# A change to a kernel

A Trainium2 kernel in raw Bass. Each change is traced through the code before it is run; then its result is given, and at the end why.

## The inputs

From the reference program:

~~~python
D_MODEL = 1024
BATCH = 1
SEQ = 512
DEPTH = 1
N_META = 16
N_HEADS = 16
HEAD_DIM = 64
D_ATTN = N_HEADS * HEAD_DIM
D_CONV = D_MODEL
CONV_WIDTH = 31
D_FF = 4 * D_MODEL
Q_BLOCK = 128
RMS_EPS = 1e-6
LN_EPS = 1e-5
PART_SIZES = [D_ATTN, D_ATTN, D_ATTN, N_HEADS, 2 * D_CONV, D_MODEL, D_MODEL]
PART_OFFSETS = [int(o) for o in np.cumsum([0] + PART_SIZES)]
N_IN = PART_OFFSETS[-1]
kernel_name = "fox_conformer_parallel_gated_hybrid"
_drawn_inputs = setup_inputs
def setup_inputs(seed: int = 0) -> dict:
    key = jax.random.key(seed)
    ks = jax.random.split(key, 20)
    nrm = lambda k, shape, fan_in: jax.random.normal(k, shape, jnp.float32) * (fan_in ** -0.5)
    gain = lambda k, shape: 1.0 + 0.02 * jax.random.normal(k, shape, jnp.float32)
    small = lambda k, shape: 0.02 * jax.random.normal(k, shape, jnp.float32)
    return {
        "x": jax.random.normal(ks[0], (BATCH, SEQ, D_MODEL), jnp.float32),
        "meta_tokens": jax.random.normal(ks[1], (N_META, D_MODEL), jnp.float32),
        "norm_mix_gain": gain(ks[2], (DEPTH, D_MODEL)),
        "w_in": nrm(ks[3], (DEPTH, D_MODEL, N_IN), D_MODEL),
        "b_forget": jax.random.uniform(ks[4], (DEPTH, N_HEADS), jnp.float32, 1.0, 6.0),
        "w_attn_out": nrm(ks[5], (DEPTH, D_ATTN, D_MODEL), D_ATTN),
        "b_glu": small(ks[6], (DEPTH, 2 * D_CONV)),
        "conv_dw_w": nrm(ks[7], (DEPTH, CONV_WIDTH, D_CONV), CONV_WIDTH),
        "conv_dw_b": small(ks[8], (DEPTH, D_CONV)),
        "conv_ln_gain": gain(ks[9], (DEPTH, D_CONV)),
        "conv_ln_bias": small(ks[10], (DEPTH, D_CONV)),
        "w_conv_out": nrm(ks[11], (DEPTH, D_CONV, D_MODEL), D_CONV),
        "b_conv_out": small(ks[12], (DEPTH, D_MODEL)),
        "w_out": nrm(ks[13], (DEPTH, D_MODEL, D_MODEL), D_MODEL),
        "norm_mlp_gain": gain(ks[14], (DEPTH, D_MODEL)),
        "w_mlp_up": nrm(ks[15], (DEPTH, D_MODEL, D_FF), D_MODEL),
        "w_mlp_down": nrm(ks[16], (DEPTH, D_FF, D_MODEL), D_FF),
        "final_norm_gain": gain(ks[17], (D_MODEL,)),
    }
def setup_inputs(seed=0):
    import zlib
    import numpy as np
    out = dict(_drawn_inputs(seed))
    spreads = {}
    factors = {'norm_mix_gain': 5.721,
     'b_glu': 7.921,
     'conv_dw_b': 14.712,
     'conv_ln_gain': 27.247,
     'conv_ln_bias': 27.649,
     'b_conv_out': 19.56,
     'norm_mlp_gain': 8.851,
     'final_norm_gain': 8.203}
    for name, (base, spread) in spreads.items():
        noise = np.random.default_rng([zlib.crc32(name.encode()), seed]).standard_normal(out[name].shape)
        drawn = base * np.exp(spread * noise) if base else spread * noise
        out[name] = __import__('jax').numpy.asarray(drawn.astype(out[name].dtype))
    for name, factor in factors.items():
        out[name] = (out[name] * factor).astype(out[name].dtype)
    return out
~~~

## The kernel

This version passes the check below. Parts that the changes do not touch are left out, as marked.

~~~python
from contextlib import ExitStack
import concourse.bass as bass
from concourse import mybir
F32 = mybir.dt.float32
F32R = mybir.dt.float32r
ALU = mybir.AluOpType
ACT = mybir.ActivationFunctionType
AX_X = mybir.AxisListType.X
P = 128
D = 1024
KT = D // P
NT = 512
META = 16
T = NT + META
H = 16
HD = 64
PAIRS = H // 2
QT = NT // P
TAPS = 31
HALF = T // 2
FF = 4 * D
BLOCKS = FF // D
RMS_EPS = 1e-6
LN_EPS = 1e-5
MASKED = 1.0e30
O_Q, O_K, O_V, O_F = 0, D, 2 * D, 3 * D
O_GLU = O_F + H
O_GA = O_GLU + 2 * D
O_GC = O_GA + D
PAD = TAPS - 1 - META
UW = PAD + T
# ... lines 32 to 38 stand in the diff
RAW = 4
SPLIT = 2
KT5 = QT + 1
VT = KT5 * P
SHORT_AT, LONG_AT = 0, 4 * P
FIRST_CELL = (0, 2, 0, 4)
CELLS = 9
N_F = 0
N_GLU = 1
N_PAIR = N_GLU + 2 * KT
N_GC = N_PAIR + 4 * PAIRS
N_AO = N_GC + KT
N_CO = N_AO + KT
# ... lines 52 to 62 left out
def build(nc, x, meta_tokens, norm_mix_gain, w_in, b_forget, w_attn_out, b_glu, conv_dw_w, conv_dw_b,
# ... lines 64 to 66 left out
    with ExitStack() as ctx:
        def sb(name, shape, dt=F32):
            return ctx.enter_context(nc.sbuf_tensor(name, shape, dt))
        def sem(name):
            return ctx.enter_context(nc.semaphore(name))
# ... lines 72 to 74 left out
        mid_hi = sb("mid_hi", [P, KT * NT], F32R)
        mid_lo = sb("mid_lo", [P, KT * NT], F32R)
        cv = sb("cv", [P, KT * NT])
        ga = sb("ga", [P, KT * NT])
        in_hi = sb("in_hi", [P, KT * T], F32R)
        in_lo = sb("in_lo", [P, KT * T], F32R)
        with ExitStack() as pairs_only:
            k_a, k_b, q_a, q_b = (pairs_only.enter_context(nc.sbuf_tensor(name, [P, 2, 2, width], F32R))
                                  for name, width in (("k_a", T), ("k_b", T), ("q_a", NT), ("q_b", NT)))
            pt_hi, pt_lo = (pairs_only.enter_context(nc.sbuf_tensor(name, [P, CELLS * P], F32R))
                            for name in ("pt_hi", "pt_lo"))
            v_hl = pairs_only.enter_context(nc.sbuf_tensor("v_hl", [P, KT5, 2, P], F32R))
        res = sb("res", [P, KT * NT])
        bc = sb("bc", [P, 2, NT])
        junk = sb("junk", [P, D])
        mean_w = sb("mean_w", [P, P])
        forget = sb("forget", [P, 3, 544])
# ... lines 92 to 115 left out
        pj = ctx.enter_context(nc.psum_tensor("pj", [P, 2, 1024], F32))
# ... lines 117 to 120 left out
        pV = pj[:, :, :].rearrange("p a b -> p (a b)")[:, 512:512 + VT]
# ... lines 122 to 136 left out
        pads = prob[:, :].rearrange("p (a b) -> p a b", b=P)
# ... lines 138 to 148 left out
        def count(k, it=None, per=0):
            return k if it is None else it * per + k
        def wait(eng, signal, k, it=None, per=0):
            if it is None and k <= 0:
                return
            assert k > 0
            eng.wait_ge(signal, count(k, it, per))
        def par(row, m):
            return prm[:, ds(m * NR + row, 1)]
        def feat(buf, m):
            return buf[:, ds(m * NT, NT)]
        def feat_in(buf, m):
            return buf[:, ds(m * NT, NT)]
        def conv_gate(m):
            return u[:, ds(m * UW, NT)]
        AT = 512 - HALF
        def prod(c, width=NT):
            if width == T:
                return pj[:, c % 2, AT:AT + T]
            return pj[:, 0, 0:NT] if c % 2 == 0 else pj[:, 1, 512:512 + NT]
# ... lines 169 to 189 left out
        s_mm = sem("s_mm")
        s_ev = sem("s_ev")
        s_vev = sem("s_vev")
        s_gev = sem("s_gev")
        s_qh = sem("s_qh")
        s_kh = sem("s_kh")
        s_dup = sem("s_dup")
        s_ql = sem("s_ql")
        s_kl = sem("s_kl")
# ... lines 199 to 216 left out
        s_f = sem("s_f")
        s_decw = sem("s_decw")
# ... lines 219 to 222 left out
        s_conv = sem("s_conv")
# ... lines 224 to 231 left out
        s_pads = sem("s_pads")
        s_pv = sem("s_pv")
        s_vT = sem("s_vT")
        s_vh = sem("s_vh")
        s_vl = sem("s_vl")
# ... lines 237 to 329 left out
        def _(pool):
# ... lines 331 to 340 left out
            for r0, rows, src in ((0, TAPS, conv_dw_w[0]), (R_BGV, 2, b_glu[0].rearrange("(a d) -> a d", d=D)),
                                  (R_CB, 1, conv_dw_b), (R_LG, 1, conv_ln_gain), (R_LB, 1, conv_ln_bias),
                                  (R_CO, 1, b_conv_out), (R_G2, 1, norm_mlp_gain)):
                pool.dma_start(prow[r0:r0 + rows, :], src).then_inc(s_par, 16)
            pool.dma_start(bf[:, :], b_forget.rearrange("a h -> h a")).then_inc(s_bf, 16)
            pool.wait_ge(s_f, 9)
            for part in range(2):
                pool.dma_start(decay_dram[part, :].rearrange("(h t) -> h t", t=T),
                               dec_rows[part]).then_inc(s_decw, 16)
            pool.wait_ge(s_decw, 32)
            def rows_back(pair, slot):
                pool.dma_start(k_b[HD:HD + 2, slot, :, :].rearrange("p h t -> p (h t)"),
                               decay_dram[:, ds(pair * (2 * T), 2 * T)]).then_inc(s_dec[slot], 16)
# ... lines 354 to 356 left out
            def add_conv(m, it=None):
                wait(pool, s_conv, KT * (TAPS_EARLY + TAPS_MID) + TAPS_LATE * (m + 1), it, 2 * TAPS_LATE)
                wait(pool, s_csum, m + 1, it, 2)
                nc.gpsimd.tensor_tensor(conv_sum[:, :], conv_sum[:, :], feat(cv, count(m, it, 2)), ALU.add).then_inc(s_csum, 1)
# ... lines 361 to 366 left out
            pool.wait_ge(s_S, 8 * PAIRS)
# ... lines 368 to 375 left out
        def _(act):
            A = nc.scalar.activation
            def high(c, it=None, per=4):
                wait(act, s_raw[c % RAW], 16 * (c // RAW + 1), it, 16 * per // RAW)
                wait(act, s_mm, c - SPLIT + 1, it, per)
                A(w_hi[:, c % SPLIT, :], raw[:, c % RAW, :], ACT.Copy).then_inc(s_hi, 1)
# ... lines 382 to 385 left out
            def token_root(i, t):
# ... lines 387 to 392 left out
                A(sd[0:n, t:t + 1], ss[0:n, t:t + 1], ACT.Sqrt, bias=eps_rms[0:n, :], scale=1.0 / D).then_inc(s_sd, 1)
            def in_high(i, t):
                act.wait_ge(s_xT, i + 1)
                A(in_cols(in_hi, t), in_psum(t), ACT.Copy).then_inc(s_inhi, 1)
            for i, t in enumerate(ORDER):
# ... lines 398 to 400 left out
                if i == 3:
                    high(0)
# ... lines 403 to 405 left out
            high(1)
            act.wait_ge(s_pT, 1)
            A(prm[:, :], pO7[:, 0:KT * NR], ACT.Copy).then_inc(s_sig, 1)
            act.wait_ge(s_sig, 1)
            high(2)
            act.wait_ge(s_f, 2)
            A(f_e, f_e, ACT.Abs).then_inc(s_f, 1)
            act.wait_ge(s_f, 3)
            A(f_e, f_e, ACT.Exp, scale=-1.0).then_inc(s_f, 1)
            act.wait_ge(s_f, 4)
            A(f_e, f_e, ACT.Ln, bias=ones[0:H, 0:1]).then_inc(s_f, 1)
            with act.Fori(0, KT // 2) as it:
                for j in range(2):
                    m = it * 2 + j
                    act.wait_ge(s_mm, it * 4 + (N_GLU + 2 * j + 1))
                    act.wait_ge(s_u, it * 2 + (j + 1))
                    A(vT[:, 0:T], prod(N_GLU + 2 * j, T), ACT.Sigmoid, bias=par(R_BGS, m)).then_inc(s_sig, 1)
                    high(N_GLU + 2 * j + 2, it)
                    high(N_GLU + 2 * j + 3, it)
            act.wait_ge(s_f, 7)
            A(dec_rows[0], f_m, ACT.Copy).then_inc(s_f, 1)
            def exponential(s, k, it=None):
                U = 8 * k + s
                wait(act, s_max, U + 1, it, 16)
                nk = META + P * (s % QT + 1)
                A(probs(s % QT, 0, nk), probs(s % QT, 0, nk), ACT.Exp, bias=nmax[:, s:s + 1], scale=-1.0,
                  accum_out=rsum[:, s:s + 1]).then_inc(s_exp, 1)
            def normalise(s, k, it=None):
                U = 8 * k + s
                wait(act, s_rinv, U + 1, it, 16)
                nk = META + P * (s % QT + 1)
                A(probs(s % QT, 0, nk), probs(s % QT, 0, nk), ACT.Copy, scale=rinv[:, s:s + 1]).then_inc(s_pn, 1)
            def probs_high(s, k, it=None):
                U = 8 * k + s
                h, q = divmod(s, QT)
                wait(act, s_T, U + 1, it, 16)
                wait(act, s_pv, 4 * k + 2 * h + q // 2, it, 8)
                A(cells(pt_hi, q), turned(q), ACT.Copy).then_inc(s_pth, 1)
            def out_copy(h, k, it=None):
                wait(act, s_pv, 4 * k + 2 * h + 2, it, 8)
                if h == 0:
                    wait(act, s_olo, k, it, 2)
                A(o_sb[h * HD:(h + 1) * HD, :], pO7[HD:P, :], ACT.Copy).then_inc(s_oa, 1)
# ... lines 449 to 502 stand in the diff
            with act.Fori(0, PAIRS // 2 - 1) as it:
# ... lines 504 to 526 stand in the diff
                        A(bc[:, 0, :], pS[:, 0:NT], ACT.Copy).then_inc(s_mus, 1)
                    if k > PAIRS and 3 <= s <= 6:
                        for m in (2 * s - 6, 2 * s - 5):
                            act.wait_ge(s_xc, m + 1)
                            wait(act, s_sqsum, m)
                            A(scratch(m), feat(cv, m), ACT.Square).then_inc(s_sq, 1)
            act.wait_ge(s_var, 1)
            A(bc[:, 1, :], pS[:, NT:2 * NT], ACT.Sqrt, bias=eps_ln[:, :]).then_inc(s_lsd, 1)
            act.wait_ge(s_mm, N_AO)
            A(conv_gate(KT - 1), prod(N_AO - 1), ACT.Copy).then_inc(s_ev, 1)
            act.wait_ge(s_ev, 2)
            def conv_high(m):
                act.wait_ge(s_s, m + 1)
                A(feat_in(in_hi, m), feat(cv, m), ACT.Copy).then_inc(s_chi, 1)
            for m in range(KT):
                if m != 1:
                    high(N_AO + m + 1)
                A(feat(ga, m), feat(ga, m), ACT.Sigmoid).then_inc(s_gas, 1)
                if m == 0:
                    high(N_AO + 2)
                act.wait_ge(s_t, m + 1)
                A(pT[:, m % 2, :], feat(cv, m), ACT.Identity, bias=par(R_LB, m), scale=par(R_LG, m)).then_inc(s_y, 1)
                A(scratch(m), feat(cv, m), ACT.Sigmoid, bias=par(R_LB, m), scale=par(R_LG, m)).then_inc(s_y, 1)
                A(conv_gate(m), conv_gate(m), ACT.Sigmoid).then_inc(s_gcs, 1)
# ... lines 551 to 553 left out
            with act.Fori(0, KT // 4) as it:
                for j in range(4):
                    m = it * 4 + j
                    high(N_CO + j + 1, it)
                    act.wait_ge(s_mix, m + 1)
                    A(feat(mid_hi, m), feat(ga, m), ACT.Copy).then_inc(s_mhi, 1)
            for m in range(KT):
                high(N_WO + m + 1)
                act.wait_ge(s_rT, m + 1)
                A(feat(res, m), pT6 if m % 2 == 0 else pO7, ACT.Copy).then_inc(s_res, 1)
                act.wait_ge(s_ev, N_WO + m - N_AO + 3)
                wait(act, s_hacc, m)
                A(scratch(m), feat(res, m), ACT.Square).then_inc(s_hsq, 1)
                A(feat_in(in_hi, m), feat(res, m), ACT.Copy, scale=par(R_G2, m)).then_inc(s_ghi, 1)
            def mlp(k, it=None, last=False):
                for j in range(KT):
                    c = N_MLP + 2 * KT * k + j
                    if not (k == 0 and j == 1):
                        high(c + 1, it, 2 * KT)
                    if k == 0 and j == 0:
                        act.wait_ge(s_hsum, 1)
                        A(bc[:, 0, :], pS[:, 0:NT], ACT.Sqrt, bias=eps_rms[:, :]).then_inc(s_hsd, 1)
                        high(c + 2)
# ... lines 577 to 579 left out
                    A(feat(mid_hi, j), scratch(j), ACT.Copy).then_inc(s_fhi, 1)
                for j in range(KT):
                    c = N_MLP + 2 * KT * k + KT + j
                    if c + 1 < N_ALL:
                        high(c + 1, it, 2 * KT)
# ... lines 585 to 588 left out
            for t in range(QT):
                act.wait_ge(s_yT, t + 1)
                wait(act, s_yss, t)
                A(junk[:, 0:D], y_psum(t), ACT.Square, accum_out=ss[:, t:t + 1]).then_inc(s_yss, 1)
                act.wait_ge(s_yss, t + 1)
                A(sd[:, t:t + 1], ss[:, t:t + 1], ACT.Sqrt, bias=eps_rms[:, :], scale=1.0 / D).then_inc(s_ysd, 1)
        @block.vector
        def _(dve):
            V = nc.vector
            def low(c, it=None, per=4):
                wait(dve, s_hi, c + 1, it, per)
                V.tensor_tensor(w_lo[:, c % SPLIT, :], raw[:, c % RAW, :], w_hi[:, c % SPLIT, :].bitcast(F32),
# ... lines 601 to 606 stand in the diff
                n = P if t < QT else META
                dve.wait_ge(s_sd, i + 2)
                V.reciprocal(rstd[0:n, t:t + 1], sd[0:n, t:t + 1]).then_inc(s_rstd, 1)
                dve.wait_ge(s_rstd, i + 1)
                V.scalar_tensor_tensor(out=xs_tok[:, t, :] if t < QT else xs_meta,
                                       in0=x_tok[:, t, :] if t < QT else x_meta, scalar=rstd[0:n, t:t + 1],
                                       in1=gain_in[0:n, :], op0=ALU.mult, op1=ALU.mult).then_inc(s_xs, 1)
            def in_low(i, t):
                dve.wait_ge(s_inhi, i + 1)
                V.tensor_tensor(in_cols(in_lo, t), in_psum(t), in_cols(in_hi, t).bitcast(F32),
                                ALU.subtract).then_inc(s_inlo, 1)
            for i, t in enumerate(ORDER):
# ... lines 619 to 621 left out
                if i == 3:
                    low(0)
# ... lines 624 to 626 left out
            low(1)
# ... lines 628 to 630 left out
            dve.wait_ge(s_mm, N_F + 1)
            dve.wait_ge(s_bf, 16)
            V.tensor_scalar(f_e, prod(N_F, T)[0:H, :], bf[:, :], None, ALU.add).then_inc(s_f, 1)
            V.tensor_scalar(f_m, prod(N_F, T)[0:H, :], bf[:, :], 0.0, ALU.add, ALU.min).then_inc(s_f, 1)
            low(2)
            dve.wait_ge(s_f, 5)
            V.tensor_tensor(f_l, f_e, f_m, ALU.subtract).then_inc(s_f, 1)
            dve.wait_ge(s_f, 6)
            dve.wait_ge(s_one, 1)
            V.tensor_tensor_scan(f_m, f_one, f_l, 0.0, ALU.mult, ALU.add).then_inc(s_f, 1)
            def tap(j, m, done):
                dst = feat(cv, m)
                src = u[:, ds(m * UW + j, NT)]
                if j == 0:
                    V.tensor_scalar(dst, src, par(0, m), par(R_CB, m), ALU.mult, ALU.add).then_inc(s_conv, 1)
                else:
                    dve.wait_ge(s_conv, done)
                    V.scalar_tensor_tensor(out=dst, in0=src, scalar=par(j, m), in1=dst, op0=ALU.mult,
                                           op1=ALU.add).then_inc(s_conv, 1)
            with dve.Fori(0, KT // 2) as it:
                for jj in range(2):
                    m = it * 2 + jj
                    g = N_GLU + 2 * jj
                    low(g + 2, it)
                    dve.wait_ge(s_mm, it * 4 + (g + 2))
                    dve.wait_ge(s_sig, it * 2 + (jj + 2))
                    V.scalar_tensor_tensor(out=u[:, ds(m * UW + PAD, T)], in0=prod(g + 1, T), scalar=par(R_BGV, m),
                                           in1=vT[:, 0:T], op0=ALU.add, op1=ALU.mult).then_inc(s_u, 1)
                    dve.wait_ge(s_u, it * 2 + (jj + 2))
                    for j in range(TAPS_EARLY):
                        if j == 3:
                            low(g + 3, it)
# ... lines 663 to 671 stand in the diff
                wait(dve, s_S, U + 1)
                wait(dve, s_T, U - 1)
                V.tensor_tensor_reduce(probs(s % QT, 0, nk), scores(s % QT), mask[:, T - nk:T], 1.0, 3.0e38,
                                       ALU.add, ALU.min, nmax[:, s:s + 1]).then_inc(s_max, 1)
            def sum_reciprocal(s, k):
                U = 8 * k + s
                wait(dve, s_exp, U + 1)
                V.reciprocal(rinv[:, s:s + 1], rsum[:, s:s + 1]).then_inc(s_rinv, 1)
            def probs_low(s, k):
                q = s % QT
                wait(dve, s_pth, 8 * k + s + 1)
                V.tensor_tensor(cells(pt_lo, q), turned(q), cells(pt_hi, q).bitcast(F32),
                                ALU.subtract).then_inc(s_ptl, 1)
            def out_add(h, k):
                wait(dve, s_oa, 2 * k + h + 1)
                o = o_sb[h * HD:(h + 1) * HD, :]
                V.tensor_tensor(o, pO7[0:HD, :], o, ALU.add).then_inc(s_ob, 1)
            def out_low(k):
                wait(dve, s_ohi, k + 1)
                V.tensor_tensor(feat(mid_lo, k), o_sb[:, :], feat(mid_hi, k).bitcast(F32),
                                ALU.subtract).then_inc(s_olo, 1)
# ... lines 693 to 749 stand in the diff
                    V.tensor_tensor(feat(cv, m), feat(cv, m), bc[:, 0, :], ALU.subtract).then_inc(s_xc, 1)
                for m in {5: (SQ_POOL,), 6: range(SQ_POOL + 1, KT)}.get(s, ()):
                    dve.wait_ge(s_sq, m + 1)
                    dve.wait_ge(s_sqsum, m + 1)
                    V.tensor_tensor(sq_sum, sq_sum, scratch(m), ALU.add).then_inc(s_sqsum, 1)
            low(N_AO + 1)
            dve.wait_ge(s_lsd, 1)
            V.reciprocal(bc[:, 1, :], bc[:, 1, :]).then_inc(s_lr, 1)
            dve.wait_ge(s_lr, 1)
            def silu(m):
                dve.wait_ge(s_y, 2 * m + 2)
                V.tensor_tensor(feat(cv, m), pT[:, m % 2, :], scratch(m), ALU.mult).then_inc(s_s, 1)
                dve.wait_ge(s_chi, m + 1)
                V.tensor_tensor(feat_in(in_lo, m), feat(cv, m), feat_in(in_hi, m).bitcast(F32),
                                ALU.subtract).then_inc(s_clo, 1)
            for m in range(KT):
                c = N_AO + m
                V.tensor_tensor(feat(cv, m), feat(cv, m), bc[:, 1, :], ALU.mult).then_inc(s_t, 1)
                if m:
                    low(c + 1)
                if m:
                    silu(m - 1)
                dve.wait_ge(s_mm, c + 1)
                dve.wait_ge(s_gas, m + 1)
                V.tensor_tensor(feat(ga, m), prod(c), feat(ga, m), ALU.mult).then_inc(s_ev, 1)
            silu(KT - 1)
            with dve.Fori(0, KT // 4) as it:
                for j in range(4):
                    m = it * 4 + j
                    c = N_CO + j
                    low(c + 1, it)
                    dve.wait_ge(s_mm, it * 4 + (c + 1))
                    dve.wait_ge(s_gcs, m + 1)
                    V.scalar_tensor_tensor(out=pT[:, j % 2, :], in0=prod(c), scalar=par(R_CO, m), in1=conv_gate(m),
                                           op0=ALU.add, op1=ALU.mult).then_inc(s_ev, 1)
                    dve.wait_ge(s_ev, it * 4 + (c - N_AO + 3))
                    V.tensor_tensor(feat(ga, m), pT[:, j % 2, :], feat(ga, m), ALU.add).then_inc(s_mix, 1)
                    dve.wait_ge(s_mhi, m + 1)
                    V.tensor_tensor(feat(mid_lo, m), feat(ga, m), feat(mid_hi, m).bitcast(F32),
                                    ALU.subtract).then_inc(s_mlo, 1)
            V.memset(bc[:, 1, :], 0.0).then_inc(s_hacc, 1)
            for m in range(KT):
                c = N_WO + m
                low(c + 1)
                dve.wait_ge(s_mm, c + 1)
                dve.wait_ge(s_res, m + 1)
                V.tensor_tensor(feat(res, m), prod(c), feat(res, m), ALU.add).then_inc(s_ev, 1)
# ... lines 797 to 800 left out
                V.scalar_tensor_tensor(out=feat_in(in_lo, m), in0=feat(res, m), scalar=par(R_G2, m),
                                       in1=feat_in(in_hi, m).bitcast(F32), op0=ALU.mult,
                                       op1=ALU.subtract).then_inc(s_glo, 1)
            def mlp(k, it=None, last=False):
                for j in range(KT):
# ... lines 806 to 813 left out
                    wait(dve, s_mm, c + 1, it, 2 * KT)
                    V.scalar_tensor_tensor(out=pT[:, j % 2, :], in0=prod(c), scalar=0.0, in1=bc[:, 0, :],
                                           op0=ALU.max, op1=ALU.mult).then_inc(s_relu, 1)
                    wait(dve, s_fhi, KT * k + j + 1, it, KT)
                    V.tensor_tensor(feat(mid_lo, j), scratch(j), feat(mid_hi, j).bitcast(F32),
                                    ALU.subtract).then_inc(s_flo, 1)
                for j in range(KT):
# ... lines 821 to 825 left out
                    wait(dve, s_mm, c + 1, it, 2 * KT)
                    V.tensor_tensor(feat(res, j), prod(c), feat(res, j), ALU.add).then_inc(s_acc, 1)
# ... lines 828 to 839 left out
            for t in range(QT):
# ... lines 841 to 845 left out
                V.scalar_tensor_tensor(out=y_tok[:, t, :], in0=y_psum(t), scalar=rstd[:, t:t + 1], in1=gain_bc,
                                       op0=ALU.mult, op1=ALU.mult).then_inc(s_y4, 1)
        @block.tensor
        def _(pe):
            mm = nc.tensor.matmul
            total = 3 * KT
            def chunk(c, i0, i1, rhs_hi, rhs_lo, width=NT, first=None):
# ... lines 853 to 869 left out
                if i1 == total:
                    last.then_inc(s_mm, 1)
            def begin(c, it=None, per=4):
                wait(pe, s_lo, c + 1, it, per)
                wait(pe, s_ev, c - N_AO + 1, it, per)
# ... lines 875 to 905 left out
            forget_products(1, 0, KT).then_inc(s_mm, 1)
            with pe.Fori(0, KT // 2) as it:
                for j in range(2):
# ... lines 909 to 914 left out
                    pe.wait_ge(s_f, 2)
                    chunk(g + 1, 0, total, in_hi, in_lo, T)
            def unit_scores(s, k, it=None):
                U = 8 * k + s
                h, q = divmod(s, QT)
                if s == 0:
                    wait(pe, s_dup, 2 * k + 2, it, 4)
                    wait(pe, s_ql, 2 * k + 2, it, 4)
                    wait(pe, s_kl, 2 * k + 2, it, 4)
# ... lines 924 to 927 left out
                dst = scores(q)
                nk = META + P * (q + 1)
                rows = HD + 2
# ... lines 931 to 935 left out
            def unit_transpose(s, k, it=None):
# ... lines 937 to 940 left out
                if q == QT - 1 and U + 2 <= 8 * PAIRS:
# ... lines 942 to 945 left out
            def half_out(h, half, k, it=None):
                q0 = 2 * half
                wait(pe, s_ptl, 8 * k + 4 * h + q0 + 2, it, 16)
                if half == 0:
                    wait(pe, s_vl, k + 1, it, 2)
                    wait(pe, s_ob, 2 * k + h, it, 4)
                dst = pO7[:, q0 * P:(q0 + 2) * P]
                for t in (0, q0 + 2, *range(1, q0 + 2)):
                    for part in (pt_hi, pt_lo):
                        grid = part[:, :].rearrange("p (c n) -> p c n", n=P)
                        first, second = FIRST_CELL[q0] + t, FIRST_CELL[q0 + 1] + t
                        flags = dict(start=t == 0 and part is pt_hi, stop=t == q0 + 1 and part is pt_lo)
                        if t < q0 + 2:
                            last = mm(dst.rearrange("p (c n) -> p c n", n=P), v_hl[:, t, h, :],
                                      grid[:, first:second + 1:second - first, :], **flags)
                        else:
                            last = mm(dst[:, P:2 * P], v_hl[:, t, h, :], grid[:, second, :], **flags)
                last.then_inc(s_pv, 1)
            def values_transpose(k, it=None):
                wait(pe, s_vev, k + 1, it, 2)
                wait(pe, s_vl, k, it, 2)
                for t in range(KT5):
                    last = nc.tensor.transpose(pV[:, t * P:(t + 1) * P], vT[:, t * P:(t + 1) * P], ident[:, :])
                last.then_inc(s_vT, 1)
            CUTS = (0, 4, 7, 11, total // 2)
            def pair_step(s, k, it=None):
                c = N_PAIR + 4 * k + s // 2
                width = T if k < PAIRS and s // 2 in (0, 2) else NT
                at = [total // 2 * (s % 2) + i for i in CUTS]
                if s % 2 == 0:
                    wait(pe, s_lo, c + 1, it, 8)
                    if k < PAIRS:
                        signal, n, per = ((s_kl, 2 * k, 4), (s_gev, k, 2), (s_vev, k + 1, 2), (s_ql, 2 * k + 2, 4))[s // 2]
                    elif c == N_GC:
                        signal, n, per = s_kl, 2 * PAIRS, 0
                    else:
                        signal, n, per = s_gev, c - N_GC + PAIRS - 1, 0
                    wait(pe, signal, n, it, per)
                if k == 0 and s == 2:
                    pe.wait_ge(s_u, KT + 1)
                chunk(c, at[0], at[1], in_hi, in_lo, width)
# ... lines 987 to 1004 stand in the diff
            pe.wait_ge(s_one, 2)
            pe.wait_ge(s_pads, 2)
            for k in range(2):
                for s in range(8):
                    pair_step(s, k)
            with pe.Fori(0, PAIRS // 2 - 1) as it:
                for k in (2, 3):
                    for s in range(8):
                        pair_step(s, k, it)
            for s in range(8):
                pair_step(s, PAIRS)
            for s in range(8):
                pair_step(s, PAIRS + 1)
                if s == 1:
                    pe.wait_ge(s_csum, KT + 1)
                    pe.wait_ge(s_mean, 1)
                    pe.wait_ge(s_max, 8 * PAIRS)
                    mm(pS[:, 0:NT], mean_w[:, :], conv_sum[:, :], start=True, stop=True).then_inc(s_mu, 1)
                if s == 7:
                    pe.wait_ge(s_sqsum, KT + 1)
                    mm(pS[:, NT:2 * NT], mean_w[:, :], sq_sum, start=True, stop=True).then_inc(s_var, 1)
            for n0, hi, lo, ready in ((N_AO, mid_hi, mid_lo, s_olo), (N_CO, in_hi, in_lo, s_clo)):
                with pe.Fori(0, KT // 4) as it:
                    for j in range(4):
                        begin(n0 + j, it)
                        chunk(n0 + j, 0, total, hi, lo,
                              first=(lambda kt: pe.wait_ge(ready, kt + 1)) if j == 0 else None)
# ... lines 1032 to 1040 left out
            def mlp_begin(c, k, j, it, up):
                wait(pe, s_lo, c + 1, it, 2 * KT)
                if k == 0 and up and j < 2:
                    pe.wait_ge(s_ev, c - N_AO + 1)
                elif up and j < 2:
                    wait(pe, s_acc, KT * k - 1 + j, it, KT)
                elif up:
                    wait(pe, s_relu, KT * k + j - 1, it, KT)
                elif j < 2:
# ... lines 1050 to 1052 left out
            def mlp(k, it=None, last=False):
                for j in range(KT):
# ... lines 1055 to 1058 left out
                    if k == 0 and j == 0:
                        pe.wait_ge(s_hacc, KT + 1)
                        mm(pS[:, 0:NT], mean_w[:, :], bc[:, 1, :], start=True, stop=True).then_inc(s_hsum, 1)
# ... lines 1062 to 1118 left out
~~~

## The check

Each version is built for the chip and then run in the instruction-level simulator with its race detector on. The run must end, and the outputs must be finite and agree with the reference within bounds. A version can fail by a data race, a semaphore race, a deadlock, NaN or inf, wrong values, a read of memory that it has not written, or a refusal by the build. The simulator fills memory that was never written with NaN and refuses most reads of bytes that still belong to an earlier tile.

## Change 1, to the kernel above

~~~diff
--- before.py
+++ after.py
@@ -32,7 +32,7 @@
 TAPS_EARLY = 10
 TAPS_MID = 2
 TAPS_LATE = TAPS - TAPS_EARLY - TAPS_MID
-TAPS_STEP = (2, 4, 1, 3, 1, 4, 0, 4)
+TAPS_STEP = (3, 3, 3, 1, 2, 2, 2, 3)
 MID_STEP = (0, 0, 3, 3, 1, 3, 3, 3)
 assert sum(TAPS_STEP) == TAPS_LATE and sum(MID_STEP) == KT * TAPS_MID
 SQ_POOL = 5
@@ -449,54 +449,74 @@
             def out_high(k, it=None):
                 wait(act, s_ob, 2 * k + 2, it, 4)
                 A(feat(mid_hi, count(k, it, 2)), o_sb[:, :], ACT.Copy).then_inc(s_ohi, 1)
-            def pair_step(s, k, it=None):
+            def projection_out(s, k, it=None):
                 c = N_PAIR + 4 * k + s // 2
-                attention_head(s, k, it)
-                if s % 2 == 0 and c > N_PAIR:
-                    wait(act, s_mm, c, it, 8)
-                if s == 0 and k > 0:
-                    A(feat(ga, count(k - 1, it, 2)), prod(c - 1), ACT.Copy).then_inc(s_gev, 1)
                 if s == 3:
                     if k == 0:
                         act.wait_ge(s_u, KT + 1)
                     wait(act, s_vl, k, it, 2)
                     A(vT[:, 0:T], prod(c - 1, T), ACT.Copy).then_inc(s_vev, 1)
-                if s in (4, 6):
-                    dst, width, scale, done = (q_a, NT, -HD ** -0.5, s_qh) if s == 4 else (k_a, T, 1.0, s_kh)
-                    for h in range(2):
-                        A(dst[0:HD, k % 2, h, :], prod(c - 1, width)[h * HD:(h + 1) * HD, :], ACT.Copy,
-                          scale=scale).then_inc(done, 1)
-                attention_tail(s, k, it)
+                elif s % 2 == 0 and c > N_PAIR:
+                    wait(act, s_mm, c, it, 8)
+                    if s == 0:
+                        A(feat(ga, count(k - 1, it, 2)), prod(c - 1), ACT.Copy).then_inc(s_gev, 1)
+                    elif s in (4, 6):
+                        dst, width, scale, done = (q_a, NT, -HD ** -0.5, s_qh) if s == 4 else (k_a, T, 1.0, s_kh)
+                        for h in range(2):
+                            A(dst[0:HD, k % 2, h, :], prod(c - 1, width)[h * HD:(h + 1) * HD, :], ACT.Copy,
+                              scale=scale).then_inc(done, 1)
+            def second_copy(s, k, it=None):
                 if s == 4:
                     wait(act, s_qh, 2 * k + 2, it, 4)
                     A(q_b[0:HD, k % 2, :, :], q_a[0:HD, k % 2, :, :].bitcast(F32), ACT.Copy).then_inc(s_dup, 1)
                 if s == 6:
                     wait(act, s_kh, 2 * k + 2, it, 4)
                     A(k_a[HD:P, k % 2, :, :], k_a[0:HD, k % 2, :, :].bitcast(F32), ACT.Copy).then_inc(s_dup, 1)
-                if s % 2 == 0 and c > N_PAIR:
-                    high(c + 1, it, 8)
-            def attention_head(s, k, it=None):
-                if s == 0 and k >= 2:
-                    normalise(7, k - 2, it)
-                if s > 0 and 1 <= k <= PAIRS:
-                    normalise(s - 1, k - 1, it)
+            def turned_out(s, k, it=None):
                 if s < 2 and k >= 2:
                     probs_high(s + 6, k - 2, it)
                 if s >= 2 and 1 <= k <= PAIRS:
                     probs_high(s - 2, k - 1, it)
-                if s == 2 and k >= 2:
-                    out_copy(1, k - 2, it)
-                if s == 3 and k >= 2:
-                    out_high(k - 2, it)
-                if s == 6 and 1 <= k <= PAIRS:
-                    out_copy(0, k - 1, it)
-            def attention_tail(s, k, it=None):
-                if s == 2 and 1 <= k <= PAIRS:
-                    wait(act, s_vT, k, it, 2)
-                    wait(act, s_pv, 4 * (k - 1), it, 8)
-                    A(v_hl[:, :, :, 0:HD], pV.rearrange("p (t h d) -> p t h d", h=2, d=HD), ACT.Copy).then_inc(s_vh, 1)
-                if 1 <= k <= PAIRS:
+            def values_high(k, it=None):
+                wait(act, s_vT, k + 1, it, 2)
+                wait(act, s_pv, 4 * k, it, 8)
+                A(v_hl[:, :, :, 0:HD], pV.rearrange("p (t h d) -> p t h d", h=2, d=HD), ACT.Copy).then_inc(s_vh, 1)
+            def pair_step(s, k, it=None):
+                c = N_PAIR + 4 * k + s // 2
+                live = 1 <= k <= PAIRS
+                if s == 0:
+                    projection_out(s, k, it)
+                    turned_out(s, k, it)
+                elif s == 2:
+                    turned_out(s, k, it)
+                    if k >= 2:
+                        out_copy(1, k - 2, it)
+                    projection_out(s, k, it)
+                elif s == 3:
+                    turned_out(s, k, it)
+                    if k >= 2:
+                        out_high(k - 2, it)
+                    if k < PAIRS:
+                        projection_out(s, k, it)
+                elif s == 6:
+                    if live:
+                        out_copy(0, k - 1, it)
+                    turned_out(s, k, it)
+                    projection_out(s, k, it)
+                else:
+                    turned_out(s, k, it)
+                    if s == 4:
+                        projection_out(s, k, it)
+                if s % 2 == 0 and c > N_PAIR:
+                    high(c + 1, it, 8)
+                if live:
                     exponential(s, k - 1, it)
+                if live and s == 2:
+                    values_high(k - 1, it)
+                if k < PAIRS:
+                    second_copy(s, k, it)
+                if live:
+                    normalise(s, k - 1, it)
             for k in range(2):
                 for s in range(8):
                     pair_step(s, k)
@@ -504,23 +524,42 @@
                 for k in (2, 3):
                     for s in range(8):
                         pair_step(s, k, it)
-            for k in (PAIRS, PAIRS + 1):
+            def gate_out(s, k):
+                c = N_PAIR + 4 * k + s // 2
+                act.wait_ge(s_mm, c)
+                if c == N_GC:
+                    A(feat(ga, KT - 1), prod(c - 1), ACT.Copy).then_inc(s_gev, 1)
+                else:
+                    m = c - 1 - N_GC
+                    act.wait_ge(s_conv, KT * (TAPS_EARLY + TAPS_MID) + TAPS_LATE * (m + 1))
+                    A(conv_gate(m), prod(c - 1), ACT.Copy).then_inc(s_gev if c < N_AO - 1 else s_ev, 1)
+            for s in range(8):
+                k = PAIRS
+                c = N_PAIR + 4 * k + s // 2
+                if s == 6:
+                    out_copy(0, k - 1)
+                turned_out(s, k)
+                if s == 2:
+                    out_copy(1, k - 2)
+                if s == 3:
+                    out_high(k - 2)
+                if s % 2 == 0:
+                    gate_out(s, k)
+                    high(c + 1)
+                exponential(s, k - 1)
+                if s == 2:
+                    values_high(k - 1)
+                normalise(s, k - 1)
+            for k in (PAIRS + 1,):
                 for s in range(8):
                     c = N_PAIR + 4 * k + s // 2
-                    attention_head(s, k)
+                    turned_out(s, k)
+                    if s == 2:
+                        out_copy(1, k - 2)
+                    if s == 3:
+                        out_high(k - 2)
                     if s % 2 == 0:
-                        act.wait_ge(s_mm, c)
-                        if c == N_GC:
-                            A(feat(ga, KT - 1), prod(c - 1), ACT.Copy).then_inc(s_gev, 1)
-                        else:
-                            m = c - 1 - N_GC
-                            act.wait_ge(s_conv, KT * (TAPS_EARLY + TAPS_MID) + TAPS_LATE * (m + 1))
-                            A(conv_gate(m), prod(c - 1), ACT.Copy).then_inc(
-                                s_gev if c < N_AO - 1 else s_ev, 1)
-                    if s % 2 == 0 and k > PAIRS:
-                        high(c + 1)
-                    attention_tail(s, k)
-                    if s % 2 == 0 and k == PAIRS:
+                        gate_out(s, k)
                         high(c + 1)
                     if k > PAIRS and s == 2:
                         act.wait_ge(s_mu, 1)
@@ -601,6 +640,8 @@
                                 ALU.subtract).then_inc(s_lo, 1)
             V.memset(f_one, 1.0).then_inc(s_one, 1)
             V.memset(vT[:, T:VT], 0.0).then_inc(s_one, 1)
+            for cell in (3, 8):
+                V.memset(pads[:, cell, META:P], 0.0).then_inc(s_pads, 1)
             V.memset(q_b[HD:HD + 2, :, :, :].bitcast(F32), -1.0).then_inc(s_one2, 1)
             dve.wait_ge(s_g1, 16)
             def scale_tokens(i, t):
@@ -663,9 +704,6 @@
                         tap(j, m, it * (2 * TAPS_EARLY) + (jj * TAPS_EARLY + j))
             dve.wait_ge(s_f, 8)
             V.tensor_tensor(dec_rows[1], f_m, dec_rows[0].bitcast(F32), ALU.subtract).then_inc(s_f, 1)
-            dve.wait_ge(s_decw, 32)
-            for cell in (3, 8):
-                V.memset(pads[:, cell, META:P], 0.0).then_inc(s_pads, 1)
             def row_least(s, k):
                 U = 8 * k + s
                 nk = META + P * (s % QT + 1)
@@ -693,57 +731,105 @@
             def taps(s, k, first, last):
                 for i in range(sum(TAPS_STEP[:s]) + first, sum(TAPS_STEP[:s]) + last):
                     tap(TAPS_EARLY + TAPS_MID + i, k - 1, KT * (TAPS_EARLY + TAPS_MID) + TAPS_LATE * (k - 1) + i)
-            def attention_head(s, k):
+            def turned_low(s, k):
                 if s < 2 and k >= 2:
                     probs_low(s + 6, k - 2)
                 if s >= 2 and 1 <= k <= PAIRS:
                     probs_low(s - 2, k - 1)
-                if s == 2 and k >= 2:
-                    out_add(1, k - 2)
-                if s == 6 and 1 <= k <= PAIRS:
-                    out_add(0, k - 1)
-                if s == 3 and k >= 2:
-                    out_low(k - 2)
+            def projection_low(s, k):
+                c = N_PAIR + 4 * k + s // 2
+                hi, dst, rows, width, scale, ready, done = (
+                    (q_a, q_a, slice(HD, P), NT, -HD ** -0.5, s_qh, s_ql) if s == 4 else
+                    (k_a, k_b, slice(0, HD), T, 1.0, s_kh, s_kl))
+                for h in range(2):
+                    wait(dve, ready, 2 * k + 2)
+                    V.scalar_tensor_tensor(out=dst[rows, k % 2, h, :], in0=prod(c - 1, width)[h * HD:(h + 1) * HD, :],
+                                           scalar=scale, in1=hi[0:HD, k % 2, h, :].bitcast(F32), op0=ALU.mult,
+                                           op1=ALU.subtract).then_inc(done, 1)
+            def values_low(k):
+                wait(dve, s_vh, k + 1)
+                V.tensor_tensor(v_hl[:, :, :, HD:P], pV.rearrange("p (t h d) -> p t h d", h=2, d=HD),
+                                v_hl[:, :, :, 0:HD].bitcast(F32), ALU.subtract).then_inc(s_vl, 1)
+            def first_step(s):
+                c = N_PAIR + s // 2
+                if s in (4, 6):
+                    projection_low(s, 0)
+                if s % 2 == 0 and s > 0:
+                    low(c + 1)
+                for i in range(sum(MID_STEP[:s]), sum(MID_STEP[:s + 1])):
+                    j, m = divmod(i, KT)
+                    tap(TAPS_EARLY + j, m, KT * (TAPS_EARLY + j) if j == 0 else KT * TAPS_EARLY + i - KT + 1)
             def pair_step(s, k):
                 c = N_PAIR + 4 * k + s // 2
-                attention_head(s, k)
-                early = TAPS_STEP[s] // 2
-                if 1 <= k <= PAIRS:
-                    taps(s, k, 0, early)
+                if s == 0:
+                    taps(s, k, 0, 1)
                     row_least(s, k - 1)
-                if s in (4, 6) and k < PAIRS:
-                    hi, dst, rows, width, scale, ready, done = (
-                        (q_a, q_a, slice(HD, P), NT, -HD ** -0.5, s_qh, s_ql) if s == 4 else
-                        (k_a, k_b, slice(0, HD), T, 1.0, s_kh, s_kl))
-                    for h in range(2):
-                        wait(dve, ready, 2 * k + 2)
-                        V.scalar_tensor_tensor(out=dst[rows, k % 2, h, :],
-                                               in0=prod(c - 1, width)[h * HD:(h + 1) * HD, :], scalar=scale,
-                                               in1=hi[0:HD, k % 2, h, :].bitcast(F32), op0=ALU.mult,
-                                               op1=ALU.subtract).then_inc(done, 1)
-                if s == 2 and 1 <= k <= PAIRS:
-                    wait(dve, s_vh, k)
-                    V.tensor_tensor(v_hl[:, :, :, HD:P], pV.rearrange("p (t h d) -> p t h d", h=2, d=HD),
-                                    v_hl[:, :, :, 0:HD].bitcast(F32), ALU.subtract).then_inc(s_vl, 1)
-                if s % 2 == 0 and c > N_PAIR:
+                    turned_low(s, k)
+                    taps(s, k, 1, 2)
                     low(c + 1)
-                if k == 0:
-                    for i in range(sum(MID_STEP[:s]), sum(MID_STEP[:s + 1])):
-                        j, m = divmod(i, KT)
-                        tap(TAPS_EARLY + j, m, KT * (TAPS_EARLY + j) if j == 0 else KT * TAPS_EARLY + i - KT + 1)
-                if 1 <= k <= PAIRS:
-                    if early < TAPS_STEP[s]:
-                        taps(s, k, early, early + 1)
                     sum_reciprocal(s, k - 1)
-                    taps(s, k, early + 1, TAPS_STEP[s])
-            for k in range(PAIRS + 1):
+                    taps(s, k, 2, 3)
+                elif s == 2:
+                    taps(s, k, 0, 2)
+                    turned_low(s, k)
+                    row_least(s, k - 1)
+                    taps(s, k, 2, 3)
+                    sum_reciprocal(s, k - 1)
+                    if k >= 2:
+                        out_add(1, k - 2)
+                    low(c + 1)
+                    values_low(k - 1)
+                elif s == 3:
+                    row_least(s, k - 1)
+                    turned_low(s, k)
+                    if k >= 2:
+                        out_low(k - 2)
+                    sum_reciprocal(s, k - 1)
+                    taps(s, k, 0, 1)
+                elif s == 4:
+                    taps(s, k, 0, 1)
+                    turned_low(s, k)
+                    row_least(s, k - 1)
+                    taps(s, k, 1, 2)
+                    sum_reciprocal(s, k - 1)
+                    if k < PAIRS:
+                        projection_low(s, k)
+                    low(c + 1)
+                elif s == 6:
+                    taps(s, k, 0, 2)
+                    out_add(0, k - 1)
+                    turned_low(s, k)
+                    row_least(s, k - 1)
+                    if k < PAIRS:
+                        projection_low(s, k)
+                    sum_reciprocal(s, k - 1)
+                    low(c + 1)
+                elif s == 7:
+                    row_least(s, k - 1)
+                    turned_low(s, k)
+                    taps(s, k, 0, 1)
+                    sum_reciprocal(s, k - 1)
+                    taps(s, k, 1, 3)
+                else:
+                    taps(s, k, 0, 1)
+                    turned_low(s, k)
+                    row_least(s, k - 1)
+                    taps(s, k, 1, TAPS_STEP[s])
+                    sum_reciprocal(s, k - 1)
+            for s in range(8):
+                first_step(s)
+            for k in range(1, PAIRS + 1):
                 for s in range(8):
                     pair_step(s, k)
             k = PAIRS + 1
             for s in range(8):
                 if s % 2 == 0:
                     low(N_PAIR + 4 * k + s // 2 + 1)
-                attention_head(s, k)
+                turned_low(s, k)
+                if s == 2:
+                    out_add(1, k - 2)
+                if s == 3:
+                    out_low(k - 2)
                 if s == 2:
                     dve.wait_ge(s_mus, 1)
                 for m in {2: range(5), 4: range(5, KT)}.get(s, ()):
@@ -987,18 +1073,17 @@
                 if 1 <= k <= PAIRS:
                     unit_scores(s, k - 1, it)
                 chunk(c, at[1], at[2], in_hi, in_lo, width)
-                if s == 1 and k >= 2:
-                    half_out(1, 1, k - 2, it)
-                if 1 <= k <= PAIRS:
-                    if s == 2:
-                        values_transpose(k - 1, it)
-                    if s in (3, 5, 7):
-                        half_out(*((0, 0), (0, 1), (1, 0))[(s - 3) // 2], k - 1, it)
+                if s == 2 and 1 <= k <= PAIRS:
+                    values_transpose(k - 1, it)
                 chunk(c, at[2], at[3], in_hi, in_lo, width)
                 if s == 0 and k >= 2:
                     unit_transpose(7, k - 2, it)
                 if s > 0 and 1 <= k <= PAIRS:
                     unit_transpose(s - 1, k - 1, it)
+                if s == 1 and k >= 2:
+                    half_out(1, 1, k - 2, it)
+                if s in (3, 5, 7) and 1 <= k <= PAIRS:
+                    half_out(*((0, 0), (0, 1), (1, 0))[(s - 3) // 2], k - 1, it)
                 chunk(c, at[3], at[4], in_hi, in_lo, width)
             pe.wait_ge(s_sig, KT + 1)
             pe.wait_ge(s_one2, 1)
~~~

### Trace

1. The hunks in order.
   - `TAPS_STEP` becomes (3, 3, 3, 1, 2, 2, 2, 3).
   - ACT `pair_step` is split into `projection_out`, `second_copy`, `turned_out` and `values_high`, and `normalise(s)` moves into step s. Touched, among others: `ga`, `vT`, `q_a`, `k_a`, `q_b`, `pt_hi`, `v_hl`, `prob`; s_gev, s_vev, s_qh, s_kh, s_dup, s_pth, s_vh, s_exp, s_pn.
   - The ACT tail for k = 8 and 9 gains `gate_out`.
   - On DVE the two `pads` memsets move to the start, and `dve.wait_ge(s_decw, 32)` is removed.
   - DVE `pair_step` is written out per step, and k = 0 becomes `first_step`.
   - On PE, `half_out` moves behind `unit_transpose`, and `values_transpose` keeps its place.

2. Tap counts. 3+3+3+1+2+2+2+3 = 19 = 31-10-2, so the assert holds. The slices issued are: s=0: 0-1, 1-2, 2-3; s=1: 0-1, 1-3; s=2: 0-2, 2-3; s=3: 0-1; s=4: 0-1, 1-2; s=5: 0-1, 1-2; s=6: 0-2; s=7: 0-1, 1-3. All 19 are issued once and in order. Each `tap` waits s_conv for its predecessor, so `KT * 12 + 19 * (m + 1)` in `gate_out` and `add_conv` keeps its meaning.

3. Does the s=3 read of `prod(c - 1, T)` still have its s_mm wait? At s=3, c = N_PAIR+4k+1. `projection_out(2)` has the same c and runs `wait(act, s_mm, c, it, 8)` first on the same queue. At k=0 that value is 18 > N_PAIR, so the wait is present. For k=0, s=0 the branch is skipped, as before. The s=0, 4 and 6 copies sit beneath their own s_mm wait.

4. PSUM overlap of `pV` and products. `pV` covers pj columns 512..1151: all of the second bank and 128 columns of the third. N_PAIR = 17 is odd, so V and K products use pj[1, 248:776], the third and fourth banks; Q and gate products use the first. Can K's matmuls at s=4 meet the DVE read in `values_low`? PE waits s_vev ≥ k+1 there; ACT makes that increment after `wait(act, s_vl, k, it, 2)`, which `values_low(k-1)` raises. The V copy follows the same wait. V at the next s=0 waits s_kl ≥ 2k, after the last K read. At k=8 the products are 512 wide in the first and fourth banks, clear of `pV`. No bank meeting results.

5. Normalise in its own step: is there a cycle? Take k=1, s=2 (U=2).
   - ACT: `turned_out` (unit 0), s_mm wait, `high`, `exponential` (s_max ≥ 3), `values_high` (s_vT ≥ 1), `normalise` (s_rinv ≥ 3).
   - DVE: turned_low (s_pth ≥ 1), row_least (s_S ≥ 3, s_T ≥ 1), reciprocal (s_exp ≥ 3), low, `values_low` (s_vh ≥ 1).
   - PE: scores 2, values transpose, transpose of unit 1.

   ACT issues `high` before the exponential, so DVE's `low` is fed. DVE takes the reciprocal before waiting s_vh. Each wait points to earlier work.

6. Steps where row_least precedes turned_low are 0, 3 and 7. Row_least(3) needs s_S ≥ U+1, issued by PE at step 3 before its transposes, and s_T ≥ U-1 from step 2. Turned_low(3) then handles unit 1, whose s_pth needs s_T from step 2. ACT does `turned_out` before `exponential`, so neither order blocks. In steps 1 and 5 the wide units 7 and 3 (five cells) go first on DVE, which tolerates a score write that must wait for them. The exact waits of `unit_scores` and `unit_transpose` are partly omitted.

7. The moved `half_out`. At step 3, `half_out(0, 0)` waits s_ptl for units 0 and 1; unit 1 is finished by ACT and DVE at step 3 from a step 2 transpose. The transpose of unit 2 ahead of it needs s_pn of unit 2, produced at the end of ACT step 2. `probs_high` of unit 2 waits s_pv ≥ 4k+1, raised in PE step 3, and ACT needs it only at step 4. At step 1, `half_out(1, 1)` follows the transpose of unit 0, ready from ACT step 0. Bank 7 reuse is still held by `wait(pe, s_ob, 2 * k + h, it, 4)`.

8. Output copies. `out_copy(1)` at s=2 needs s_pv 4(k-1) from step 1. `out_add(1)` waits s_oa, `out_high` at s=3 waits s_ob, `out_low` waits s_ohi. `out_copy(0)` at s=6 waits s_olo and s_pv from step 5; DVE's `out_add(0)` waits s_oa and heads its step after two taps. The order is closed by these counters.

9. Loop arithmetic. In Fori, k=2: `values_high(1)` waits s_vT 2 and s_pv 4, `probs_high(6, 0)` waits s_pv 3, `out_high(0)` waits s_ob 2; all are positive, so the assert passes. Per-trip steps 16, 8, 4 and 2 match two pairs per trip.

10. Tail. At k=8, s=0, c = 49 = N_GC, so `gate_out` writes `ga` block 7 and raises s_gev. At k=9 ACT issues `high` after `gate_out`, and DVE's `low` precedes turned_low; ACT's `turned_out` needs no DVE work of that step. No cycle appears.

11. The pads. The memsets now run with no wait, and row_least never writes META:P of cells 3 and 8. Do early users share bytes with `prob`? The definitions of `prob`, `dec_rows`, `f_one` and the token buffers are left out. The removed s_decw wait hints that `dec_rows` may once have lain there. `forget` with three 544-wide rows could hold the gate rows, and could also hold `dec_rows` over dead rows, but neither is shown. The printed consumer is ordered by `pe.wait_ge(s_pads, 2)`.

12. Did the s_decw wait order anything else on DVE? `rows_back` writes partitions 64..65 of `k_b`; `projection_low` writes 0..63. Among the visible DVE writes after it, `k_b` low rows, `cv` and `q_a` are other named tensors. No printed line shows an access losing its order.

13. Weighing. The schedule traces without a cycle or a lost wait. The riskiest access is the early `pads` memset; `pe.wait_ge(s_pads, 2)` closes its use, while possible sharing with earlier bytes stays unseen. The forecast is a pass, with an ordering or value fault from that memset as the remaining risk.

Verdict before the run: it passes the check (chance of passing: 66 in 100).

### Result

The version failed with a data race.

~~~text
RaceCondition: Single-core race (core 0)
WRITE(q_b) without proper synchronization with prior op READ(forget) which is DVE instruction #133, but this WRITE is only synchronized with DVE instructions through #125.
Prior Instruction I-2329 : DVE TensorTensor wait:S[s_f]>=8 out=[dt.float32r@pt_lo_set:[[1152, 16], [1, 528]]] in=[dt.float32@forget_set+544:[[1632, 16], [1, 528]], dt.float32@pt_hi_set:[[1152, 16], [1, 528]]] op=AluOpType.subtract  update:S[s_f]++1
Current Instruction I-750 : ACT Activation wait:S[s_qh]>=2 out=[dt.float32r@q_b_set:[[2048, 64], [1, 1024]]] in=[dt.float32@q_a_set:[[2048, 64], [1, 1024]], 0, 1, 0] func=ActivationFunctionType.Copy  update:S[s_dup]++1
~~~

## Trying a fix

The message pairs ACT's `q_b` copy (I-750, wait s_qh ≥ 2) with DVE's read of `forget` (I-2329, #133), the `dec_rows[1]` subtraction that raises s_f to 9. The `pairs_only` space is reused: `k_a`, `k_b` and `q_a` fill 25088 bytes, as do `res`, `bc`, `junk` and `mean_w`, so `forget` starts where `q_b` does. Formerly the `pads` memsets followed that subtraction, and `pe.wait_ge(s_pads, 2)` carried it through s_mm ≥ 19 to ACT. Moved to the start, they carry nothing; low(18) comes from the GLU loop, before #133. A repair must order the subtraction before ACT's first `q_b` copy. Waiting on s_f at PE's entry does so for every ACT write behind a pair product and leaves the memsets early.

~~~diff
--- before.py
+++ after.py
@@ -1090,4 +1090,5 @@
             pe.wait_ge(s_one, 2)
             pe.wait_ge(s_pads, 2)
+            pe.wait_ge(s_f, 9)
             for k in range(2):
                 for s in range(8):
~~~

The printed increments of s_f end at 9 with the subtraction, which DVE issues before `first_step`, so the new wait closes no cycle. ACT's copy stands behind s_mm ≥ 19 and so behind #133. The dropped s_decw wait still matters for DMA reads of `pt_hi` and `pt_lo`; s_dec likely orders those through left-out lines of `unit_scores`. Hidden bytes under the early `pads` memsets and the later schedule remain the risk, smaller than the fault closed. Chance of passing: 78 in 100.

The patched version passed the check.

The run confirms that ordering the `dec_rows[1]` subtraction before ACT's first `q_b` copy removes the race; the patched version was not run on a chip. The patch cures the fault but adds more order than needed: PE's first two pair products could overlap the subtraction. A wait in ACT's `second_copy` at k = 0 would be narrower. That s_dec orders the DMA reads is a guess at left-out lines, and the early memsets were not tested alone.

## Why change 1 failed

The rule is that a write to reused bytes must follow the last read of the earlier tensor, through semaphores when two engines are involved. It is the message's rule; the Trainium skill's architecture page likewise calls unsynced concurrent access by independent engines a real hazard, so a chip could read overwritten rows, though that timing was not run. Before the change, DVE's program order put the subtraction ahead of the `pads` memsets, whose signal PE awaited.

The trace in hindsight. Step 12 went wrong: "No printed line shows an access losing its order." It listed only later DVE writes and treated differently named tensors as different bytes. The moved memsets had ordered other engines, through s_pads and PE.

Step 11 left sharing unseen and considered only the memset's own bytes. The printed allocations settle the deciding overlap, since `with ExitStack() as pairs_only:` ends before `res`. Listing the printed uses of s_pads then shows what `pe.wait_ge(s_pads, 2)` had been carrying besides the pads.

Step 13's "without a cycle or a lost wait" repeats the error, and its residual risk names the memset's own bytes, while the race was on `q_b`. The message also places `dec_rows` in `pt_hi` and `pt_lo`, not in the dead rows of `forget` that step 11 allowed.

To carry over. When a wait is removed or the instruction behind it moves earlier, follow the semaphore that instruction raises into every engine, and recheck each pair of tensors whose bytes overlap, for instance because an inner allocation scope closed.
